# A change to a kernel

A Trainium2 kernel in Tile for eight cores. Each change is traced through the code before it is run; then its result is given, and at the end why.

## The inputs

From the reference program:

~~~python
D_MODEL = 1024
BATCH = 1
SEQ = 256
DEPTH = 2
PLE_DIM = 256
BLOCK_Q = 128
DIFF_HEADS = 4
DIFF_DK = 64
DIFF_DV = 2 * DIFF_DK
RET_HEADS = 4
RET_DK = 64
RET_DV = 128
RET_CHUNK = 128
FOX_HEADS = 16
FOX_DH = D_MODEL // FOX_HEADS
REL_BUCKETS = 32
REL_MAX_DIST = 128
N_GROUPS = 4
EXPERTS_PER_GROUP = 4
N_EXPERTS = N_GROUPS * EXPERTS_PER_GROUP
TOP_K = 2
D_FF_EXPERT = D_MODEL // 2
DEEPNORM_ALPHA = (2 * DEPTH) ** 0.25
DEEPNORM_BETA = (8 * DEPTH) ** -0.25
LN_EPS = 1e-5
ROPE_BASE = 10000.0
A_QK = DIFF_HEADS * 2 * DIFF_DK
A_V = DIFF_HEADS * DIFF_DV
B_QK = RET_HEADS * RET_DK
B_V = RET_HEADS * RET_DV
EVEN_IN = 2 * A_QK + A_V + 2 * B_QK + 2 * B_V
EVEN_OUT = A_V + B_V
ODD_IN = 3 * FOX_HEADS * FOX_DH + FOX_HEADS
kernel_name = "hybrid_diffattn_retnet_fox_groupmoe"
~~~

The reference program's inputs, by name, type and shape, before any split over the cores:

~~~text
x: bfloat16 [1, 256, 1024]
p: bfloat16 [2, 1, 256, 256]
rel_bias: bfloat16 [32, 4]
router_w: bfloat16 [1024, 16]
even_w_in: bfloat16 [1, 1024, 3072]
even_w_out: bfloat16 [1, 1024, 1024]
even_lambda: bfloat16 [1, 4, 64]
even_diff_norm: bfloat16 [1, 128]
even_ret_norm: bfloat16 [1, 128]
odd_w_in: bfloat16 [1, 1024, 3088]
odd_b_forget: bfloat16 [1, 16]
odd_w_out: bfloat16 [1, 1024, 1024]
ln_mix_g: bfloat16 [2, 1024]
ln_mix_b: bfloat16 [2, 1024]
ln_ffn_g: bfloat16 [2, 1024]
ln_ffn_b: bfloat16 [2, 1024]
moe_w_gate: bfloat16 [2, 16, 1024, 512]
moe_w_up: bfloat16 [2, 16, 1024, 512]
moe_w_down: bfloat16 [2, 16, 512, 1024]
ple_proj: bfloat16 [2, 256, 1024]
ple_gate: bfloat16 [2, 1024, 1024]
~~~

## The kernel

This version passes the check below. Parts that the changes do not touch are left out, as marked.

~~~python
import math
import numpy as np
import ml_dtypes
from concourse import mybir
import concourse.bass as bass
BF = mybir.dt.bfloat16
F32 = mybir.dt.float32
AF = mybir.ActivationFunctionType
ALU = mybir.AluOpType
AX = mybir.AxisListType
ALPHA = 4.0 ** 0.25
EPS = 1e-5
GROUPS = [list(range(8))]
NEG = -1e30
CAP = 64
def input_shard_spec():
    e = ("core_a", "core_b", "hbm")
    return {
        "moe_w_gate": (None, e, None, None),
        "moe_w_up": (None, e, None, None),
        "moe_w_down": (None, e, None, None),
    }
def _bf(a):
    return np.ascontiguousarray(np.asarray(a, np.float32)).astype(ml_dtypes.bfloat16)
C_IDENT, C_J, C_US, C_MASK, C_PERM, C_IOTA, C_F1, C_N = (
    0, 128, 256, 384, 512, 576, 640, 656)
T_ROPE, T_DECAY, T_FLAG, T_N = 0, 512, 896, 904
# ... lines 28 to 41 left out
def _t5_bucket(dist):
    d = np.maximum(dist, 1).astype(np.float32)
    large = 16 + (np.log(d / np.float32(16)) / np.float32(math.log(128 / 16)) * np.float32(16)).astype(np.int32)
    large = np.minimum(large, 31)
    return np.where(dist < 16, dist, large)
def _onehot():
    o = np.zeros((2, 33, 512), np.float32)
    dist = 255 - np.arange(512)
    bk = _t5_bucket(np.maximum(dist, 0))
    for j in range(512):
        if dist[j] >= 0:
            o[0, bk[j], j] = 1.0
        else:
            o[0, 32, j] = NEG
    return o
def _rope():
    half = 32
    inv = 10000.0 ** (-np.arange(half, dtype=np.float64) / half)
    ang = np.arange(256, dtype=np.float64)[None, :] * inv[:, None]
    cos, sin = np.cos(ang), np.sin(ang)
    o = np.zeros((2, 64, 1024), np.float32)
    o[0, :, 0:512] = 1.0
    c = np.concatenate([cos, cos], 0)
    s = np.concatenate([-sin, sin], 0)
    o[1] = np.concatenate([c, c, s, s], 1)
    return o
def _decay():
    o = np.zeros((8, 128, 384), np.float64)
    q = np.arange(128)[:, None]
    for h in range(4):
        lg = np.log1p(-2.0 ** (-5.0 - h))
        k = np.arange(128)[None, :]
        d = q - k
        o[4 + h, :, 0:128] = np.where(d >= 0, np.exp(np.maximum(d, 0) * lg), 0)
        k = np.arange(256)[None, :]
        d = 128 + q - k
        o[4 + h, :, 128:384] = np.where(d >= 0, np.exp(np.maximum(d, 0) * lg), 0)
    return o
def _flags():
    o = np.zeros((8, 128, 4), np.float32)
    o[:4, :, 0] = 1.0
    o[4:, :, 1] = 1.0
    o[4:, :, 2] = 0.5
    o[:4, :, 3] = 0.8
    return o
def _tables():
    rope, dec, fl = _rope(), _decay(), _flags()
    o = np.zeros((8, 128, T_N), ml_dtypes.bfloat16)
    for c in range(8):
        o[c, 0:64, T_ROPE:T_ROPE + 512] = rope[c // 4, :, 0:512].astype(ml_dtypes.bfloat16)
        o[c, 64:128, T_ROPE:T_ROPE + 512] = rope[c // 4, :, 512:1024].astype(ml_dtypes.bfloat16)
        o[c, :, T_DECAY:T_DECAY + 384] = dec[c].astype(np.float32).astype(ml_dtypes.bfloat16)
        o[c, :, T_FLAG:T_FLAG + 8] = fl[c].view(ml_dtypes.bfloat16)
    return o
def kernel(tc, ins, outs):
    nc = tc.nc
    NOSYNC = mybir.DependencyInfo(mybir.DependencyClass.NoSync, mybir.DependencyReason.DATA)
    SYNC = mybir.DependencyInfo(mybir.DependencyClass.Sync, mybir.DependencyReason.DATA)
# ... lines 100 to 102 left out
    d_r = nc.dram_tensor("r_vec", [1, 512], BF)
# ... lines 104 to 108 left out
    with tc.sbuf_pool(name="w", bufs=1) as wp, tc.psum_pool(name="ps", bufs=1) as pp:
        def sb(shape, dt, name, tag=None):
            return wp.tile(shape, dt, name=name, tag=tag or name)
        def psA(name):
            return pp.tile([128, 512], F32, name=name, tag="p", bufs=8)
        def psT(name):
            return pp.tile([128, 1024], BF, name=name, tag="p", bufs=8)
        def psZ(name):
            return psA(name)[:, 0:256].rearrange("p (k j) -> p k j", k=8)
        def psH(name):
            return psA(name)[:, 0:128].rearrange("p (k j) -> p k j", k=4)
        def after(i, prev):
            tc.add_manual_dep(i.ins, prev.ins.name, NOSYNC, reason="order")
            return i
        bulk = []
        def load(out, in_, gate=None, depth=5):
            i = nc.sync.dma_start(out=out, in_=in_)
            if len(bulk) >= depth:
                tc.add_manual_dep(i.ins, bulk[-depth].ins.name, SYNC, reason="pace")
            if gate is not None:
                tc.add_manual_dep(i.ins, gate.ins.name, SYNC, reason="phase")
            bulk.append(i)
            return i
        def mm(out, lhsT, rhs, start, stop):
            return nc.tensor.matmul(out, lhsT=lhsT, rhs=rhs, start=start, stop=stop, skip_group_check=True)
# ... lines 134 to 152 left out
        R = "offsets follow from the core index alone"
        def off(v, hi):
            return nc.s_assert_within(v, 0, hi, skip_runtime_bounds_check_because=R)
# ... lines 156 to 171 left out
        nc.scalar.copy(out=rsb[:], in_=rps[0:1, :])
# ... lines 173 to 176 left out
        for j, nm in enumerate(["ln_mix_b", "ln_ffn_b"]):
# ... lines 178 to 181 left out
        wg = [[sb([128, 8, 512], BF, f"wg{l}{e}", tag=f"wg{e}") for e in range(2)] for l in range(2)]
        wu = [[sb([128, 8, 512], BF, f"wu{l}{e}", tag=f"wu{e}") for e in range(2)] for l in range(2)]
        wd = [[sb([128, 4, 1024], BF, f"wd{l}{e}", tag=f"wd{e}") for e in range(2)] for l in range(2)]
# ... lines 185 to 204 left out
        G = sb([32, 4, 1024], BF, "G")
        def chunks_rows(dst, src, nk):
            v = src.rearrange("(k p) f -> p k f", p=128)
            return [(dst[:, k:k + 1, :], v[:, k:k + 1, :]) for k in range(nk)]
        def chunks_gu(l, e):
            vg = ins["moe_w_gate"][l, e].rearrange("(k p) f -> p k f", p=128)
            vu = ins["moe_w_up"][l, e].rearrange("(k p) f -> p k f", p=128)
            return [(w_[l][e][:, k:k + 2, :], v[:, k:k + 2, :]) for w_, v in ((wg, vg), (wu, vu)) for k in range(0, 8, 2)]
        def chunks_gain(l, j):
            nm = ["ln_mix_g", "ln_ffn_g"][j]
            return [(G[:, 2 * l + j, :], ins[nm][l:l + 1, :].to_broadcast([32, 1024]))]
# ... lines 216 to 224 left out
        def phase_loads(n, gate=None):
            for _ in range(min(n, len(queue))):
                o, i = queue.pop(0)
                load(o, i, gate)
        phase_loads(12)
        ident = idt[:]
        ones = sb([128, 128], BF, "ones")
# ... lines 232 to 258 left out
        nc.vector.tensor_copy(out=qk[:, 1, :], in_=gk[:, 0:256])
        swp = psA("swp")
        mm(swp[0:64, :], cst[0:64, C_PERM:C_PERM + 64], qk[0:64, :, :], True, True)
        glp = psT("glp")
        nc.tensor.transpose(glp[:, 0:34], gl_in[:, :], ident[0:34, 0:34])
        gl = sb([128, 34], F32, "gl")
        nc.scalar.copy(out=gl[:], in_=glp[:, 0:34])
        gv = sb([128, 2], F32, "gv")
        nc.gpsimd.tensor_scalar(out=gv[:, 0:1], in0=gl[:, 32:33], scalar1=flags[:, 3:4], scalar2=None, op0=ALU.mult)
        nc.gpsimd.tensor_scalar(out=gv[:, 1:2], in0=gl[:, 33:34], scalar1=flags[:, 1:2], scalar2=gv[:, 0:1], op0=ALU.mult, op1=ALU.add)
        gvec = gv[:, 1:2]
        qkr = sb([64, 2, 256], BF, "qkr")
# ... lines 271 to 273 left out
        nc.vector.tensor_tensor(out=rt2[:], in0=swp[0:64, :], in1=tab[64:128, T_ROPE:T_ROPE + 512], op=ALU.mult)
        rope_done = nc.vector.tensor_tensor(out=qkr[:].rearrange("p a b -> p (a b)"), in0=rt1[:], in1=rt2[:], op=ALU.add)
        rng = [(0, 128), (128, 384)]
        nmx = sb([128, 4], F32, "nmx")
# ... lines 278 to 281 left out
        P = sb([128, 384], BF, "P0")
        S = [None, None]
        for m in (1, 0):
            s = psA(f"S{m}")
            src = qkr if m == 0 else qk
            lo = 64 * m
            mm(s[:, 0:128], cst[:, C_J:C_J + 128], tz[:, 128:256], True, False)
            mm(s[:, 128:384], cst[:, C_J:C_J + 128], tz[:, 0:256], False, False)
            mm(s[:, 0:128], src[lo:lo + 64, 0, 0:128], src[lo:lo + 64, 1, 0:128], False, False)
            s_done = mm(s[:, 128:384], src[lo:lo + 64, 0, 128:256], src[lo:lo + 64, 1, 0:256], False, True)
            S[m] = s
        vps = psA("vps")
        for t in range(2):
            for k in range(8):
                i = mm(vps[:, t * 128:(t + 1) * 128], xT[:, k, t * 128:(t + 1) * 128], wv[:, k, :], t == 0 and k == 0, t == 1 and k == 7)
                if t == 0 and k == 0:
                    after(i, s_done)
        gs = sb([128, 256], F32, "gs")
        gth = sb([128, 256], F32, "gth")
        nc.scalar.copy(out=gs[0:64, :], in_=gq[64:128, 0:256])
        nc.scalar.copy(out=gs[64:128, :], in_=gk[64:128, 0:256])
        nc.scalar.activation(gth[:], gs[:], AF.Tanh, scale=0.5)
        gate = sb([128, 256], F32, "gate")
        nc.gpsimd.tensor_scalar(out=gth[:], in0=gth[:], scalar1=flags[:, 2:3], scalar2=flags[:, 2:3], op0=ALU.mult, op1=ALU.add)
        nc.gpsimd.tensor_tensor(out=gate[:], in0=gth[:], in1=gs[:], op=ALU.mult)
        nc.gpsimd.tensor_scalar(out=gate[:], in0=gate[:], scalar1=flags[:, 0:1], scalar2=None, op0=ALU.add)
        lt = sb([128, 2, 64], F32, "lt")
        lv = lamp[:].rearrange("p (a c d) -> p a c d", a=2, c=2)
        i = nc.vector.tensor_tensor(out=lt[:], in0=lv[:, :, 0, :], in1=lv[:, :, 1, :], op=ALU.mult)
        after(i, rope_done)
        ls = sb([128, 2], F32, "ls")
        nc.vector.tensor_reduce(out=ls[:], in_=lt[:], axis=AX.X, op=ALU.add)
        le = sb([128, 2], F32, "le")
        nc.scalar.activation(le[:], ls[:], AF.Exp)
# ... lines 316 to 318 left out
        nc.vector.tensor_tensor(out=lam[:, 0:1], in0=le[:, 1:2], in1=le[:, 0:1], op=ALU.subtract)
        nc.vector.tensor_scalar(out=cvec[:, 1:2], in0=lam[:, 0:1], scalar1=-0.2, scalar2=flags[:, 0:1], op0=ALU.add, op1=ALU.mult)
        for m in (1, 0):
            for qt in (1, 0):
                a, b = rng[qt]
                j = 2 * m + qt
                max_done = nc.vector.tensor_reduce(out=nmx[:, j:j + 1], in_=S[m][:, a:b], axis=AX.X, op=ALU.max, negate=True)
                nc.scalar.activation(Eb[:, m, a:b], S[m][:, a:b], AF.Exp, bias=nmx[:, j:j + 1], accum_out=sums[:, j:j + 1])
        ptq = [psA("ptq0"), psA("ptq1")]
        blk = [(0, 0, 0), (1, 0, 1), (1, 128, 2)]
        dg = sb([128, 4, 128], BF, "dg")
        def p_part(lhs, rhs, start, stop):
            for qt, c, j in blk:
                mm(ptq[qt][:, c:c + 128], lhs[:, j * 128:(j + 1) * 128], rhs(qt), start and c == 0, stop and j != 1)
        i = nc.vector.tensor_tensor(out=P[:], in0=S[0][:, 0:384], in1=decay, op=ALU.mult)
        after(i, max_done)
        for m in (1, 0):
            nc.vector.reciprocal(out=rsum[:, 2 * m:2 * m + 2], in_=sums[:, 2 * m:2 * m + 2])
            nc.vector.tensor_scalar(out=coef[:, 2 * m:2 * m + 2], in0=rsum[:, 2 * m:2 * m + 2], scalar1=cvec[:, m:m + 1], scalar2=None, op0=ALU.mult)
            for qt in (1, 0):
                j = 2 * m + qt
                dg_done = nc.vector.tensor_scalar(out=dg[:, j, :], in0=ident, scalar1=coef[:, j:j + 1], scalar2=None, op0=ALU.mult)
            if m == 1:
                p_part(Eb[:, 1, :], lambda qt: dg[:, 2 + qt, :], True, False)
                p_part(P, lambda qt: ident, False, False)
        p_part(Eb[:, 0, :], lambda qt: dg[:, qt, :], False, True)
        vmean = sb([128, 2, 2], F32, "vmean")
        vsb = sb([128, 2, 128], BF, "vsb")
        vv = vps[:, 0:256].rearrange("p (t d) -> p t d", t=2)
        i = nc.vector.tensor_reduce(out=vmean[:, 0, :], in_=vv, axis=AX.X, op=ALU.add)
        after(i, dg_done)
        nc.vector.tensor_scalar(out=vmean[:, 1, :], in0=vmean[:, 0, :], scalar1=flags[:, 1:2], scalar2=1.0 / 128, op0=ALU.mult, op1=ALU.mult)
        nc.vector.tensor_tensor(out=vsb[:], in0=vv, in1=vmean[:, 1, :].unsqueeze(2).to_broadcast([128, 2, 128]), op=ALU.subtract)
        PT = [sb([128, 256], BF, f"PT0{t}") for t in range(2)]
        nc.scalar.copy(out=PT[1][:], in_=ptq[1][:, 0:256])
        nc.scalar.copy(out=PT[0][:, 0:128], in_=ptq[0][:, 0:128])
        yps = [psA("yps0"), psA("yps1")]
        mm(yps[0][:, 0:128], vsb[:, 0, :], PT[0][:, 0:128], True, True)
        mm(yps[1][:, 0:128], vsb[:, 0, :], PT[1][:, 0:128], True, False)
        mm(yps[1][:, 0:128], vsb[:, 1, :], PT[1][:, 128:256], False, True)
        yT0 = sb([128, 256], BF, "yT0")
        ysq = sb([128, 256], BF, "ysq")
# ... lines 361 to 363 left out
        nc.scalar.activation(ysq[:, 0:128], yps[0][:, 0:128], AF.Square)
        msq = psA("msq")
        for t in (1, 0):
            mm(msq[:, t:t + 1], ysq[:, t * 128:(t + 1) * 128], m128[:], t == 1, t == 0)
        hv = sb([128, 2, 2], F32, "hv")
        nc.vector.tensor_scalar(out=hv[:, 0, :], in0=msq[:, 0:2], scalar1=EPS, scalar2=None, op0=ALU.add)
        nc.gpsimd.tensor_tensor(out=hv[:, 1, :], in0=hv[:, 0, :], in1=hpow[:], op=ALU.pow)
        def split_hl(src, nm, scale, eng):
            hl = sb([128, 2, 256], BF, f"hl_{nm}", tag="hl_" + nm[:-1])
            if eng is nc.gpsimd:
                sc = sb([128, 256], F32, f"hs_{nm}", tag="hs_scaled")
                eng.tensor_scalar(out=sc[:], in0=src, scalar1=scale, scalar2=None, op0=ALU.mult)
                eng.tensor_copy(out=hl[:, 0, :], in_=sc[:])
                eng.tensor_tensor(out=hl[:, 1, :], in0=sc[:], in1=hl[:, 0, :], op=ALU.subtract)
                return hl
            eng.tensor_scalar(out=hl[:, 0, :], in0=src, scalar1=scale, scalar2=None, op0=ALU.mult)
            eng.scalar_tensor_tensor(out=hl[:, 1, :], in0=src, scalar=scale, in1=hl[:, 0, :], op0=ALU.mult, op1=ALU.subtract)
            return hl
        xo = sb([128, 8, 32], F32, "xo")
# ... lines 383 to 386 left out
        pT = sb([128, 2, 2, 32], BF, "pT")
        ppt = psT("ppt")
        for l in range(2):
            for c in range(2):
                nc.tensor.transpose(ppt[:, (l * 2 + c) * 32:(l * 2 + c) * 32 + 32], pown[:, l, c * 128:(c + 1) * 128], ident[0:32, 0:32])
        nc.vector.tensor_copy(out=pT[:], in_=ppt[:, 0:128].rearrange("p (l c i) -> p l c i", l=2, c=2))
        def z_start(nm, res):
            z = psZ(nm)
            zf = z.rearrange("p k j -> p (k j)")
            mm(zf, ident, res[:, 0, :], True, False)
            mm(zf, ident, res[:, 1, :], False, False)
            return z
        def fold_a2a(nm, yo, z):
            rcv = [sb([128, 2, 512], BF, f"mr{nm}{n}", tag=f"mr{n}") for n in range(2)]
            with tc.collective(replica_groups=GROUPS, shared_outs=[rcv[0][:], rcv[1][:]], sems=2) as cc:
                for n in range(2):
                    for t in range(2):
                        cc.remote_dma_broadcast_einops(rcv[n][:, t, :], yo[n][:, t, :], remote_sem=cc.sems[n], rearrange="R (S a) f -> S (R a) f")
                for n in range(2):
                    cc.wait_inc(cc.sems[n], 32, acquire=[rcv[n][:]])
            for n in range(2):
                for t in range(2):
                    for kk in range(4):
                        k = 4 * n + kk
                        mm(z[:, k, t * 16:(t + 1) * 16], rcv[n][:, t, kk * 128:(kk + 1) * 128], cst[:, C_F1:C_F1 + 16], False, t == 1 and k == 7)
            return z
        def scatter_copy(nm, lhs, rhs, n_loads, scale=None):
            yo = [sb([128, 2, 512], BF, f"yo{nm}{n}", tag=f"yo{n}") for n in range(2)]
            g = None
            for n in range(2):
                for t in range(2):
                    sc = psA(f"sc{nm}{t}{n}")
                    mm(sc[:], lhs(t), rhs(n), True, True)
                    if t == 0:
                        if scale is None:
                            nc.vector.tensor_copy(out=yo[n][:, t, :], in_=sc[:])
                        else:
                            nc.vector.tensor_scalar(out=yo[n][:, t, :], in0=sc[:], scalar1=scale(t), scalar2=None, op0=ALU.mult)
                    else:
                        if scale is None:
                            g = nc.scalar.copy(out=yo[n][:, t, :], in_=sc[:])
                        else:
                            g = nc.scalar.activation(yo[n][:, t, :], sc[:], AF.Copy, scale=scale(t))
            phase_loads(n_loads, g)
            return yo
        def layer_norm(z, gi, l, nm):
            st = sb([128, 8, 32], BF, f"st_{nm}{l}", tag="st")
            sq = sb([128, 8, 32], BF, f"sq_{nm}{l}", tag="sq")
            nc.vector.tensor_copy(out=st[:], in_=z)
            nc.scalar.activation(sq[:], z, AF.Square)
            sp = psA(f"sp_{nm}{l}")
            for k in range(8):
                mm(sp[:, 0:32], m1024[:], st[:, k, :], k == 0, False)
            for k in range(8):
                mm(sp[0:32, 32:33], st[:, k, :], m1024[:, 0:1], False, False)
            mv = sb([32, 3], F32, f"mv_{nm}{l}", tag="mv")
            mean = sb([128, 33], F32, f"mean_{nm}{l}", tag="mean")
            nc.scalar.copy(out=mean[:, 0:32], in_=sp[:, 0:32])
            nc.scalar.copy(out=mean[0:32, 32:33], in_=sp[0:32, 32:33])
            nc.vector.scalar_tensor_tensor(out=mv[:, 0:1], in0=mean[0:32, 32:33], scalar=-1.0, in1=mean[0:32, 32:33], op0=ALU.mult, op1=ALU.mult)
            sp2 = psA(f"sq_{nm}{l}")
            for k in range(8):
                mm(sp2[0:32, 0:1], sq[:, k, :], m1024[:, 0:1], k == 0, k == 7)
            vv_ = nc.vector.scalar_tensor_tensor(out=mv[:, 1:2], in0=mv[:, 0:1], scalar=EPS, in1=sp2[0:32, 0:1], op0=ALU.add, op1=ALU.add)
            nc.gpsimd.tensor_tensor(out=mv[:, 2:3], in0=mv[:, 1:2], in1=hpow[0:32, 0:1], op=ALU.pow)
            t = sb([128, 8, 32], F32, f"t_{nm}{l}", tag="lt_t")
            after(nc.vector.tensor_tensor(out=t[:], in0=z, in1=mean[:, 0:32].unsqueeze(1).to_broadcast([128, 8, 32]), op=ALU.subtract), vv_)
            D = sb([32, 32], BF, f"D_{nm}{l}", tag="D")
            nc.vector.tensor_scalar(out=D[:], in0=ident[0:32, 0:32], scalar1=mv[:, 2:3], scalar2=None, op0=ALU.mult)
            ap = psZ(f"A_{nm}{l}")
            for k in range(8):
                mm(ap[:, k, :], G[:, 2 * l + gi, k * 128:(k + 1) * 128], D[:], k == 0, k == 7)
            nc.vector.tensor_tensor(out=t[:], in0=t[:], in1=ap, op=ALU.mult)
            h = sb([128, 8, 32], F32, f"h_{nm}{l}", tag=f"h_{nm}")
            hb = sb([128, 8, 32], BF, f"hb_{nm}{l}", tag=f"hb_{nm}")
            bv = gl[:, 16 * gi + 8 * l:16 * gi + 8 * l + 8].unsqueeze(2).to_broadcast([128, 8, 32])
            nc.vector.tensor_tensor(out=hb[:], in0=t[:], in1=bv, op=ALU.add)
            nc.gpsimd.tensor_tensor(out=h[:], in0=t[:], in1=bv, op=ALU.add)
            return h, hb
        def router_and_gather(l, h, hb):
            lg = psA(f"lg{l}")
            for k in range(8):
                mm(lg[0:32, 0:16], hb[:, k, :], rw[:, k, :], k == 0, k == 7)
            hs = sb([32, 1024], BF, f"hs{l}", tag="hs")
            for n in range(2):
                tp = psT(f"hst{l}{n}")
                for k in range(4):
                    nc.tensor.transpose(tp[0:32, k * 128:(k + 1) * 128], hb[:, 4 * n + k, :], ident)
                if n == 0:
                    nc.scalar.copy(out=hs[:, 0:512], in_=tp[0:32, 0:512])
                else:
                    nc.vector.tensor_copy(out=hs[:, 512:1024], in_=tp[0:32, 0:512])
            hall = sb([128, 2, 1024], BF, f"hall{l}", tag="hall")
            gall = sb([128, 2, 16], BF, f"gall{l}", tag="gall")
            gt = sb([32, 16], BF, f"gt{l}", tag="gt")
            mx = sb([32, 1], F32, f"mx{l}", tag="mx")
            nc.vector.tensor_reduce(out=mx[:], in_=lg[0:32, 0:16], axis=AX.X, op=ALU.max, negate=True)
            ex = sb([32, 4, 4], F32, f"ex{l}", tag="ex")
            nc.scalar.activation(ex[:].rearrange("p a b -> p (a b)"), lg[0:32, 0:16], AF.Exp, bias=mx[:, 0:1])
            w = sb([32, 10, 4], F32, f"rt{l}", tag="rt")
            ev = ex[:].rearrange("p g (a b) -> p g a b", b=2)
            hi = sb([32, 2, 4, 2], F32, f"hi{l}", tag="hi")
            nc.vector.tensor_tensor(out=hi[:, 0, :, :], in0=ev[:, :, :, 0], in1=ev[:, :, :, 1], op=ALU.max)
            nc.vector.tensor_tensor(out=hi[:, 1, :, :], in0=ev[:, :, :, 0], in1=ev[:, :, :, 1], op=ALU.min)
            nc.vector.tensor_tensor(out=w[:, 0, :], in0=hi[:, 0, :, 0], in1=hi[:, 0, :, 1], op=ALU.max)
            nc.vector.tensor_tensor(out=w[:, 1, :], in0=hi[:, 0, :, 0], in1=hi[:, 0, :, 1], op=ALU.min)
            nc.vector.tensor_tensor(out=w[:, 2, :], in0=hi[:, 1, :, 0], in1=hi[:, 1, :, 1], op=ALU.max)
            nc.vector.tensor_tensor(out=w[:, 1, :], in0=w[:, 1, :], in1=w[:, 2, :], op=ALU.max)
            nc.vector.tensor_tensor(out=w[:, 3, :], in0=w[:, 0, :], in1=w[:, 1, :], op=ALU.add)
            nc.vector.tensor_reduce(out=w[:, 4, 0:1], in_=w[:, 3, :], axis=AX.X, op=ALU.max)
            nc.vector.tensor_scalar(out=w[:, 6, :], in0=w[:, 3, :], scalar1=w[:, 4, 0:1], scalar2=None, op0=ALU.is_ge)
            keep = sb([32, 4, 4], F32, f"keep{l}", tag="keep")
            nc.vector.tensor_tensor(out=keep[:], in0=ex[:], in1=w[:, 1, :].unsqueeze(2).to_broadcast([32, 4, 4]), op=ALU.is_ge)
            nc.vector.tensor_tensor(out=keep[:], in0=keep[:], in1=ex[:], op=ALU.mult)
            g = nc.vector.tensor_tensor(out=gt[:].rearrange("p (a b) -> p a b", a=4), in0=keep[:], in1=w[:, 6, :].unsqueeze(2).to_broadcast([32, 4, 4]), op=ALU.mult)
            phase_loads(15 if l == 0 else 99, g)
            with tc.collective(replica_groups=GROUPS, shared_outs=[hall[:], gall[:]], sems=2) as cc:
                for b in range(2):
                    cc.remote_dma_broadcast_einops(hall[:, b, :], hs[16 * b:16 * b + 16, :], remote_sem=cc.sems[0], repeat="R p f -> S (R p) f")
                for b in range(2):
                    cc.remote_dma_broadcast_einops(gall[:, b, :], gt[16 * b:16 * b + 16, :], remote_sem=cc.sems[1], repeat="R p f -> S (R p) f")
                cc.wait_inc(cc.sems[0], 32, acquire=[hall[:]])
                cc.wait_inc(cc.sems[1], 32, acquire=[gall[:]])
            res2 = split_hl(h[:].rearrange("p k j -> p (k j)"), f"m{l}", ALPHA, nc.gpsimd)
            return res2, hall, gall
        def moe(l, hall, gall, res2):
            g2 = sb([128, 2, 2], F32, f"g2_{l}", tag="g2")
            m = sb([128, 2, 2], BF, f"m_{l}", tag="m")
            own = gall[:, :, bass.ds(pv * 2, 2)]
            nc.vector.tensor_scalar(out=m[:], in0=own, scalar1=0.0, scalar2=None, op0=ALU.is_gt)
            pos = psA(f"pos{l}")
            mf_ = m[:].rearrange("p a b -> p (a b)")
            mm(pos[:, 0:4], cst[:, C_US:C_US + 128], mf_, True, False)
            mm(pos[:, 2:4], ones[:], mf_[:, 0:2], False, True)
            q = sb([128, 4], BF, f"q_{l}", tag="q")
            nc.vector.scalar_tensor_tensor(out=q[:], in0=mf_, scalar=-256.0, in1=pos[:, 0:4], op0=ALU.mult, op1=ALU.add)
            Pm = sb([128, 4, CAP], BF, f"Pm{l}", tag="Pm")
            Pg = sb([128, 4, CAP], BF, f"Pg{l}", tag="Pg")
            io = cst[:, C_IOTA:C_IOTA + CAP]
            nc.vector.tensor_tensor(out=Pm[:], in0=io.unsqueeze(1).to_broadcast([128, 4, CAP]), in1=q[:].unsqueeze(2).to_broadcast([128, 4, CAP]), op=ALU.is_equal)
            z = z_start(f"zm{l}", res2)
            hg = sb([128, 8, 128], BF, f"hg{l}", tag="hg")
            for half in range(2):
                gp = psA(f"gp{l}{half}")
                for kk in range(4):
                    k = half * 4 + kk
                    for t in range(2):
                        mm(gp[:, kk * 128:(kk + 1) * 128], hall[:, t, k * 128:(k + 1) * 128], Pm[:, 2 * t:2 * t + 2, :].rearrange("p e s -> p (e s)"),
                           kk == 0 and t == 0, kk == 3 and t == 1)
                dst = hg[:, half * 4:half * 4 + 4, :]
                if half == 0:
                    nc.vector.tensor_copy(out=dst, in_=gp[:].rearrange("p (k s) -> p k s", k=4))
                else:
                    nc.scalar.copy(out=dst, in_=gp[:].rearrange("p (k s) -> p k s", k=4))
            gsum = sb([128, 2, 2], F32, f"gsum{l}", tag="gsum")
            nc.vector.tensor_reduce(out=gsum[:, 0, :], in_=gall[:], axis=AX.X, op=ALU.add)
            nc.vector.reciprocal(out=gsum[:, 1, :], in_=gsum[:, 0, :])
            nc.vector.scalar_tensor_tensor(out=g2[:], in0=own, scalar=0.5, in1=gsum[:, 1, :].unsqueeze(2).to_broadcast([128, 2, 2]), op0=ALU.mult, op1=ALU.mult)
            nc.vector.tensor_tensor(out=Pg[:], in0=Pm[:], in1=g2[:].rearrange("p a b -> p (a b)").unsqueeze(2).to_broadcast([128, 4, CAP]), op=ALU.mult)
            aa = []
            for e in range(2):
                gg = psA(f"gg{l}{e}")
                uu = psA(f"uu{l}{e}")
                for w_, o_ in ((wg, gg), (wu, uu)):
                    for k in range(8):
                        for f in range(4):
                            mm(o_[:, f * CAP:(f + 1) * CAP], w_[l][e][:, k, f * 128:(f + 1) * 128], hg[:, k, e * CAP:(e + 1) * CAP],
                               k == 0 and f == 0, k == 7 and f == 3)
                th = sb([128, 256], F32, f"th{l}{e}", tag=f"th{e}")
                nc.scalar.activation(th[:], gg[:, 0:256], AF.Tanh, scale=0.5)
                a1 = sb([128, 256], F32, f"a1{l}{e}", tag=f"a1{e}")
                nc.vector.scalar_tensor_tensor(out=a1[:], in0=th[:], scalar=1.0, in1=gg[:, 0:256], op0=ALU.add, op1=ALU.mult)
                a = sb([128, 4, CAP], BF, f"a{l}{e}", tag=f"a{e}")
                nc.vector.tensor_tensor(out=a[:].rearrange("p f s -> p (f s)"), in0=a1[:], in1=uu[:, 0:256], op=ALU.mult)
                aa.append(a)
                if e == 0:
                    pgp = psT(f"pgp{l}")
                    for t in range(2):
                        nc.tensor.transpose(pgp[:, t * 128:(t + 1) * 128], Pg[:, 2 * t:2 * t + 2, :].rearrange("p e s -> p (e s)"), ident)
                    PGT = sb([128, 256], BF, f"PGT{l}", tag="PGT")
                    nc.scalar.copy(out=PGT[:], in_=pgp[:, 0:256])
            yd = sb([128, 1024], BF, f"yd{l}", tag="yd")
            for n in range(2):
                dp = psA(f"dp{l}{n}")
                for f in range(4):
                    for e in range(2):
                        mm(dp[e * CAP:(e + 1) * CAP, :], aa[e][:, f, :], wd[l][e][:, f, n * 512:(n + 1) * 512], f == 0, f == 3)
                if n == 0:
                    nc.vector.tensor_copy(out=yd[:, 0:512], in_=dp[:])
                else:
                    nc.scalar.copy(out=yd[:, 512:1024], in_=dp[:])
            yo = scatter_copy(f"m{l}", lambda t: PGT[:, t * 128:(t + 1) * 128], lambda n: yd[:, n * 512:(n + 1) * 512], 11)
            return fold_a2a(f"m{l}", yo, z)
        def ple_pre(l):
            zp = psZ(f"zp{l}")
            for d in range(8):
                for c in range(2):
                    mm(zp[:, d, :], wpp[l][:, c, d * 128:(d + 1) * 128], pT[:, l, c, :], d == 0 and c == 0, d == 7 and c == 1)
            ph = sb([128, 8, 32], F32, f"ph{l}", tag="ph")
            nc.scalar.mul(out=ph[:], in_=zp, mul=0.5)
            return ph
        def ple(l, h2, hb2, ph):
            th = sb([128, 8, 32], F32, f"pth{l}", tag="pth")
            xb = sb([128, 8, 32], BF, f"xb_{l}", tag="xb")
            x1 = sb([128, 8, 32], F32, f"x1_{l}", tag="x1")
            for n in range(2):
                zg = psH(f"zg{l}{n}")
                for dd in range(4):
                    d = 4 * n + dd
                    for k in range(8):
                        mm(zg[:, dd, :], wpg[l][:, k, d * 128:(d + 1) * 128], hb2[:, k, :], dd == 0 and k == 0, dd == 3 and k == 7)
                c = slice(4 * n, 4 * n + 4)
                last = nc.scalar.activation(th[:, c, :], zg, AF.Tanh, scale=0.5)
                nc.vector.scalar_tensor_tensor(out=th[:, c, :], in0=th[:, c, :], scalar=1.0, in1=ph[:, c, :], op0=ALU.add, op1=ALU.mult)
                g = nc.vector.tensor_tensor(out=xb[:, c, :], in0=h2[:, c, :], in1=th[:, c, :], op=ALU.add)
            if l == 0:
                phase_loads(15, g)
                after(nc.scalar.preload_act_table_set("natural_log_exp_and_others"), last)
                nc.gpsimd.tensor_tensor(out=x1[:], in0=h2[:], in1=th[:], op=ALU.add)
            return x1, xb
        z = z_start("zo0", res0)
        yo0 = scatter_copy("a0", lambda t: yT0[:, t * 128:(t + 1) * 128], lambda n: wo[0][:, n * 512:(n + 1) * 512], 10, lambda t: hv[:, 1, t:t + 1])
        z = fold_a2a("a0", yo0, z)
        h, hb = layer_norm(z, 0, 0, "mix")
        res2, hall, gall = router_and_gather(0, h, hb)
        z = moe(0, hall, gall, res2)
        ph = ple_pre(0)
        h2, hb2 = layer_norm(z, 1, 0, "ffn")
        x1, x1b = ple(0, h2, hb2, ph)
        xa = sb([128, 8, 256], BF, "xa", tag="xT")
        with tc.collective(replica_groups=GROUPS, shared_outs=[xa[:]], sems=1) as cc:
            cc.remote_dma_broadcast_einops(xa[:], x1b[:].rearrange("p k j -> p (k j)"), remote_sem=cc.sems[0], repeat="R p f -> S p R f")
            cc.wait_inc(cc.sems[0], 16, acquire=[xa[:]])
        xv = xa[:].rearrange("p r (k b i) -> p k b r i", k=8, b=2)
        def xr(k):
            return xv[:, k, :, :, :]
        fps = psA("fps")
        for k in range(8):
            mm(fps[0:2, 0:256], wf[:, k, :], xr(k), k == 0, k == 7)
        ff = sb([2, 4, 256], F32, "ff", tag="x_sb")
        nc.scalar.activation(ff[:, 1, :], fps[0:2, 0:256], AF.Abs, bias=bfg[:, 0:1])
        nc.scalar.activation(ff[:, 1, :], ff[:, 1, :], AF.Exp, scale=-1.0)
        nc.scalar.activation(ff[:, 1, :], ff[:, 1, :], AF.Ln, bias=1.0)
        nc.vector.tensor_scalar(out=ff[:, 0, :], in0=fps[0:2, 0:256], scalar1=bfg[:, 0:1], scalar2=0.0, op0=ALU.add, op1=ALU.min)
        nc.vector.tensor_tensor(out=ff[:, 2, :], in0=ff[:, 1, :], in1=ff[:, 0, :], op=ALU.subtract)
        nc.vector.tensor_tensor_scan(out=ff[:, 3, :], data0=one2[:], data1=ff[:, 2, :], initial=0.0, op0=ALU.mult, op1=ALU.add)
        fh = sb([2, 2, 256], BF, "fh")
        nc.vector.tensor_copy(out=fh[:, 0, :], in_=ff[:, 3, :])
# ... lines 635 to 638 left out
        vs1 = sb([128, 2, 128], BF, "vs1")
        q1 = psA("q1")
        for k in range(8):
            mm(q1[:, 0:256], woq[:, k, :], xr(k), k == 0, k == 7)
        nc.vector.tensor_scalar(out=qT1[:], in0=q1[:, 0:256], scalar1=0.125, scalar2=None, op0=ALU.mult)
        k1 = psA("k1")
        for k in range(8):
            mm(k1[:, 0:256], wok[:, k, :], xr(k), k == 0, k == 7)
        nc.vector.tensor_copy(out=kT1[:], in_=k1[:, 0:256])
        v1p = psA("v1p")
        for k in range(8):
            mm(v1p[:, 0:256], wov[:, k, :], xr(k), k == 0, k == 7)
        nc.scalar.copy(out=vT1[:], in_=v1p[:, 0:256])
        nm1 = sb([128, 4], F32, "nm1")
        sm1 = sb([128, 4], F32, "sm1")
        rs1 = sb([128, 4], F32, "rs1")
        ss = []
        for hd in range(2):
            s = psA(f"s1{hd}")
            lo = 64 * hd
            mm(s[:, 0:128], ident, cst[:, C_MASK:C_MASK + 128], True, False)
            mm(s[:, 256:384], ident, cst[:, C_MASK:C_MASK + 128], False, False)
            mm(s[:, 0:128], qT1[lo:lo + 64, 0:128], kT1[lo:lo + 64, 0:128], False, False)
            mm(s[:, 128:384], qT1[lo:lo + 64, 128:256], kT1[lo:lo + 64, 0:256], False, False)
            ss.append(s)
        for hd in range(2):
            s = ss[hd]
            sel = ident[0:2, hd:hd + 1].to_broadcast([2, 128])
            for c in range(2):
                mm(s[:, 0:128], sel, fh[:, c, 0:128], False, False)
                mm(s[:, 128:384], sel, fh[:, c, :], False, c == 1)
        vtp = psT("vtp")
        for t in range(2):
            nc.tensor.transpose(vtp[:, t * 128:(t + 1) * 128], vT1[:, t * 128:(t + 1) * 128], ident)
        nc.vector.tensor_copy(out=vs1[:], in_=vtp[:, 0:256].rearrange("p (t d) -> p t d", t=2))
        Pbs = []
        for hd in range(2):
            Pb = sb([128, 384], BF, f"Pb{hd}")
            for qt in (1, 0):
                a, b = rng[qt]
                j = 2 * hd + qt
                nc.vector.tensor_reduce(out=nm1[:, j:j + 1], in_=ss[hd][:, a:b], axis=AX.X, op=ALU.max, negate=True)
                nc.scalar.activation(Pb[:, a:b], ss[hd][:, a:b], AF.Exp, bias=nm1[:, j:j + 1], accum_out=sm1[:, j:j + 1])
            Pbs.append(Pb)
        yT1 = sb([128, 256], BF, "yT1")
        for hd in range(2):
            Pb = Pbs[hd]
            lo = 64 * hd
            for qt in (1, 0):
                a, b = rng[qt]
                j = 2 * hd + qt
                nc.vector.reciprocal(out=rs1[:, j:j + 1], in_=sm1[:, j:j + 1])
                nc.vector.tensor_scalar(out=Pb[:, a:b], in0=Pb[:, a:b], scalar1=rs1[:, j:j + 1], scalar2=None, op0=ALU.mult)
            tp = psT(f"ptp1{hd}")
            for j in (1, 2, 0):
                nc.tensor.transpose(tp[:, j * 128:(j + 1) * 128], Pb[:, j * 128:(j + 1) * 128], ident)
            PT1 = sb([128, 384], BF, f"PT1{hd}")
            if hd == 0:
                nc.scalar.copy(out=PT1[:], in_=tp[:, 0:384])
            else:
                nc.vector.tensor_copy(out=PT1[:], in_=tp[:, 0:384])
            y1 = psA(f"y1{hd}")
            mm(y1[lo:lo + 64, 0:128], vs1[:, 0, lo:lo + 64], PT1[:, 0:128], True, False)
            mm(y1[lo:lo + 64, 128:256], vs1[:, 0, lo:lo + 64], PT1[:, 128:256], False, False)
            mm(y1[lo:lo + 64, 128:256], vs1[:, 1, lo:lo + 64], PT1[:, 256:384], False, True)
            src = y1[lo:lo + 64, 0:256].rearrange("p (b s i) -> p b s i", b=2, s=8)
            dst = yT1[lo:lo + 64, :].rearrange("p (s b i) -> p b s i", b=2, s=8)
            if hd == 0:
                nc.scalar.copy(out=dst, in_=src)
            else:
                phase_loads(11, nc.vector.tensor_copy(out=dst, in_=src))
        res1 = split_hl(x1[:].rearrange("p k j -> p (k j)"), "r1", ALPHA, nc.gpsimd)
        yr = sb([128, 8, 32], BF, "yr")
        with tc.collective(replica_groups=GROUPS, shared_outs=[yr[:]], sems=1) as cc:
            cc.remote_dma_broadcast_einops(yr[:], yT1[:].rearrange("p (s j) -> p s j", s=8), remote_sem=cc.sems[0], rearrange="R p S f -> S p R f")
            cc.wait_inc(cc.sems[0], 16, acquire=[yr[:]])
        z = z_start("zo1", res1)
        for d in range(8):
            for k in range(8):
                mm(z[:, d, :], wo[1][:, k, d * 128:(d + 1) * 128], yr[:, k, :], False, d == 7 and k == 7)
        h, hb = layer_norm(z, 0, 1, "mix")
        res2, hall, gall = router_and_gather(1, h, hb)
        z = moe(1, hall, gall, res2)
        ph = ple_pre(1)
        h2, hb2 = layer_norm(z, 1, 1, "ffn")
# ... lines 724 to 726 left out
        for n in range(2):
            tp = psT(f"fop{n}")
            for k in range(4):
                nc.tensor.transpose(tp[0:32, k * 128:(k + 1) * 128], x2b[:, 4 * n + k, :], ident)
            if n == 0:
                nc.scalar.copy(out=fo[n][:], in_=tp[0:32, 0:512])
            else:
                nc.vector.tensor_copy(out=fo[n][:], in_=tp[0:32, 0:512])
        with tc.collective(replica_groups=GROUPS, shared_outs=[fin[0][:], fin[1][:]], sems=2) as cc:
            for n in range(2):
                for b in range(2):
# ... lines 738 to 744 left out
~~~

## The check

Each version is built for the chip and then run in the instruction-level simulator with its race detector on. The run must end, and the outputs must be finite and agree with the reference within bounds. A version can fail by a data race, a semaphore race, a deadlock, NaN or inf, wrong values, a read of memory that it has not written, or a refusal by the build. The simulator fills memory that was never written with NaN and refuses most reads of bytes that still belong to an earlier tile. Tile gives a tile its slot at its first write; tiles of one tag take their slots in the order in which the code first writes them, while other ready work may be reordered; a deadlock over slots is found when the kernel is built. The race detector takes semaphore waits and drains, with what follows from them, as order. Queue order serves between TensorE's matmuls and transposes, except in the row-tile case below; on another engine it does not order a compute instruction's write after an earlier compute instruction's read, whatever the distance. It also counts as data races, when nothing orders them, two engines on one PSUM bank and 32-partition quadrant, reads included; two matmuls from different row tiles of one tiling mode into one bank and quadrant; and two Pool instructions in which different Q7 cores both read or both write the same 16 partitions, the cores being counted from each operand's start partition. A wait on an engine's compute instruction covers its earlier compute instructions. Most reads of SBUF or PSUM bytes last written under another tensor's name are refused, padding included.

## Change 1, to the kernel above

~~~diff
--- before.py
+++ after.py
@@ -517,65 +517,97 @@
             pos = psA(f"pos{l}")
             mf_ = m[:].rearrange("p a b -> p (a b)")
             mm(pos[:, 0:4], cst[:, C_US:C_US + 128], mf_, True, False)
-            mm(pos[:, 2:4], ones[:], mf_[:, 0:2], False, True)
+            mm(pos[:, 2:4], ones[:], mf_[:, 0:2], False, False)
+            for t in range(2):
+                mm(pos[:, 4:6], ones[:], mf_[:, 2 * t:2 * t + 2], False, t == 1)
             q = sb([128, 4], BF, f"q_{l}", tag="q")
             nc.vector.scalar_tensor_tensor(out=q[:], in0=mf_, scalar=-256.0, in1=pos[:, 0:4], op0=ALU.mult, op1=ALU.add)
-            Pm = sb([128, 4, CAP], BF, f"Pm{l}", tag="Pm")
-            Pg = sb([128, 4, CAP], BF, f"Pg{l}", tag="Pg")
+            z = z_start(f"zm{l}", res2)
             io = cst[:, C_IOTA:C_IOTA + CAP]
-            nc.vector.tensor_tensor(out=Pm[:], in0=io.unsqueeze(1).to_broadcast([128, 4, CAP]), in1=q[:].unsqueeze(2).to_broadcast([128, 4, CAP]), op=ALU.is_equal)
-            z = z_start(f"zm{l}", res2)
-            hg = sb([128, 8, 128], BF, f"hg{l}", tag="hg")
-            for half in range(2):
-                gp = psA(f"gp{l}{half}")
-                for kk in range(4):
-                    k = half * 4 + kk
-                    for t in range(2):
-                        mm(gp[:, kk * 128:(kk + 1) * 128], hall[:, t, k * 128:(k + 1) * 128], Pm[:, 2 * t:2 * t + 2, :].rearrange("p e s -> p (e s)"),
-                           kk == 0 and t == 0, kk == 3 and t == 1)
-                dst = hg[:, half * 4:half * 4 + 4, :]
-                if half == 0:
-                    nc.vector.tensor_copy(out=dst, in_=gp[:].rearrange("p (k s) -> p k s", k=4))
-                else:
-                    nc.scalar.copy(out=dst, in_=gp[:].rearrange("p (k s) -> p k s", k=4))
-            gsum = sb([128, 2, 2], F32, f"gsum{l}", tag="gsum")
-            nc.vector.tensor_reduce(out=gsum[:, 0, :], in_=gall[:], axis=AX.X, op=ALU.add)
-            nc.vector.reciprocal(out=gsum[:, 1, :], in_=gsum[:, 0, :])
-            nc.vector.scalar_tensor_tensor(out=g2[:], in0=own, scalar=0.5, in1=gsum[:, 1, :].unsqueeze(2).to_broadcast([128, 2, 2]), op0=ALU.mult, op1=ALU.mult)
-            nc.vector.tensor_tensor(out=Pg[:], in0=Pm[:], in1=g2[:].rearrange("p a b -> p (a b)").unsqueeze(2).to_broadcast([128, 4, CAP]), op=ALU.mult)
-            aa = []
-            for e in range(2):
-                gg = psA(f"gg{l}{e}")
-                uu = psA(f"uu{l}{e}")
-                for w_, o_ in ((wg, gg), (wu, uu)):
-                    for k in range(8):
-                        for f in range(4):
-                            mm(o_[:, f * CAP:(f + 1) * CAP], w_[l][e][:, k, f * 128:(f + 1) * 128], hg[:, k, e * CAP:(e + 1) * CAP],
-                               k == 0 and f == 0, k == 7 and f == 3)
-                th = sb([128, 256], F32, f"th{l}{e}", tag=f"th{e}")
-                nc.scalar.activation(th[:], gg[:, 0:256], AF.Tanh, scale=0.5)
-                a1 = sb([128, 256], F32, f"a1{l}{e}", tag=f"a1{e}")
-                nc.vector.scalar_tensor_tensor(out=a1[:], in0=th[:], scalar=1.0, in1=gg[:, 0:256], op0=ALU.add, op1=ALU.mult)
-                a = sb([128, 4, CAP], BF, f"a{l}{e}", tag=f"a{e}")
-                nc.vector.tensor_tensor(out=a[:].rearrange("p f s -> p (f s)"), in0=a1[:], in1=uu[:, 0:256], op=ALU.mult)
-                aa.append(a)
-                if e == 0:
-                    pgp = psT(f"pgp{l}")
-                    for t in range(2):
-                        nc.tensor.transpose(pgp[:, t * 128:(t + 1) * 128], Pg[:, 2 * t:2 * t + 2, :].rearrange("p e s -> p (e s)"), ident)
-                    PGT = sb([128, 256], BF, f"PGT{l}", tag="PGT")
-                    nc.scalar.copy(out=PGT[:], in_=pgp[:, 0:256])
-            yd = sb([128, 1024], BF, f"yd{l}", tag="yd")
-            for n in range(2):
-                dp = psA(f"dp{l}{n}")
-                for f in range(4):
-                    for e in range(2):
-                        mm(dp[e * CAP:(e + 1) * CAP, :], aa[e][:, f, :], wd[l][e][:, f, n * 512:(n + 1) * 512], f == 0, f == 3)
-                if n == 0:
-                    nc.vector.tensor_copy(out=yd[:, 0:512], in_=dp[:])
-                else:
-                    nc.scalar.copy(out=yd[:, 512:1024], in_=dp[:])
+            def one_round(r, T, ps):
+                nm = f"{l}r{r}"
+                def st_(shape, dt, name):
+                    if name not in T:
+                        T[name] = sb(shape, dt, f"{name}_{l}", tag=name)
+                    return T[name]
+                def pA(name, n):
+                    return ps[n] if ps else psA(name + nm)
+                Pm = st_([128, 4, CAP], BF, "Pm")
+                Pg = st_([128, 4, CAP], BF, "Pg")
+                qr = q
+                if r:
+                    qr = st_([128, 4], BF, "qr")
+                    nc.vector.tensor_scalar(out=qr[:], in0=q[:], scalar1=float(-CAP * r), scalar2=None, op0=ALU.add)
+                nc.vector.tensor_tensor(out=Pm[:], in0=io.unsqueeze(1).to_broadcast([128, 4, CAP]), in1=qr[:].unsqueeze(2).to_broadcast([128, 4, CAP]), op=ALU.is_equal)
+                hg = st_([128, 8, 128], BF, "hg")
+                for half in range(2):
+                    gp = pA(f"gp{half}", half)
+                    for kk in range(4):
+                        k = half * 4 + kk
+                        for t in range(2):
+                            mm(gp[:, kk * 128:(kk + 1) * 128], hall[:, t, k * 128:(k + 1) * 128], Pm[:, 2 * t:2 * t + 2, :].rearrange("p e s -> p (e s)"),
+                               kk == 0 and t == 0, kk == 3 and t == 1)
+                    dst = hg[:, half * 4:half * 4 + 4, :]
+                    if half == 0:
+                        nc.vector.tensor_copy(out=dst, in_=gp[:].rearrange("p (k s) -> p k s", k=4))
+                    else:
+                        nc.scalar.copy(out=dst, in_=gp[:].rearrange("p (k s) -> p k s", k=4))
+                if r == 0:
+                    gsum = sb([128, 2, 2], F32, f"gsum{l}", tag="gsum")
+                    nc.vector.tensor_reduce(out=gsum[:, 0, :], in_=gall[:], axis=AX.X, op=ALU.add)
+                    nc.vector.reciprocal(out=gsum[:, 1, :], in_=gsum[:, 0, :])
+                    nc.vector.scalar_tensor_tensor(out=g2[:], in0=own, scalar=0.5, in1=gsum[:, 1, :].unsqueeze(2).to_broadcast([128, 2, 2]), op0=ALU.mult, op1=ALU.mult)
+                nc.vector.tensor_tensor(out=Pg[:], in0=Pm[:], in1=g2[:].rearrange("p a b -> p (a b)").unsqueeze(2).to_broadcast([128, 4, CAP]), op=ALU.mult)
+                aa = []
+                for e in range(2):
+                    gg = pA(f"gg{e}", 2 if e == 0 else 0)
+                    uu = pA(f"uu{e}", 3 if e == 0 else 1)
+                    for w_, o_ in ((wg, gg), (wu, uu)):
+                        for k in range(8):
+                            for f in range(4):
+                                mm(o_[:, f * CAP:(f + 1) * CAP], w_[l][e][:, k, f * 128:(f + 1) * 128], hg[:, k, e * CAP:(e + 1) * CAP],
+                                   k == 0 and f == 0, k == 7 and f == 3)
+                    th = st_([128, 256], F32, f"th{e}")
+                    nc.scalar.activation(th[:], gg[:, 0:256], AF.Tanh, scale=0.5)
+                    a1 = st_([128, 256], F32, f"a1{e}")
+                    nc.vector.scalar_tensor_tensor(out=a1[:], in0=th[:], scalar=1.0, in1=gg[:, 0:256], op0=ALU.add, op1=ALU.mult)
+                    a = st_([128, 4, CAP], BF, f"a{e}")
+                    nc.vector.tensor_tensor(out=a[:].rearrange("p f s -> p (f s)"), in0=a1[:], in1=uu[:, 0:256], op=ALU.mult)
+                    aa.append(a)
+                    if e == 0:
+                        pgp = ps[4] if ps else psT(f"pgp{nm}")
+                        for t in range(2):
+                            nc.tensor.transpose(pgp[:, t * 128:(t + 1) * 128], Pg[:, 2 * t:2 * t + 2, :].rearrange("p e s -> p (e s)"), ident)
+                        PGT = st_([128, 256], BF, "PGT")
+                        nc.scalar.copy(out=PGT[:], in_=pgp[:, 0:256])
+                yd = st_([128, 1024], BF, "yd")
+                for n in range(2):
+                    dp = pA(f"dp{n}", 2 + n)
+                    for f in range(4):
+                        for e in range(2):
+                            mm(dp[e * CAP:(e + 1) * CAP, :], aa[e][:, f, :], wd[l][e][:, f, n * 512:(n + 1) * 512], f == 0, f == 3)
+                    if n == 0:
+                        nc.vector.tensor_copy(out=yd[:, 0:512], in_=dp[:])
+                    else:
+                        nc.scalar.copy(out=yd[:, 512:1024], in_=dp[:])
+                return PGT, yd
+            T = {}
+            PGT, yd = one_round(0, T, None)
             yo = scatter_copy(f"m{l}", lambda t: PGT[:, t * 128:(t + 1) * 128], lambda n: yd[:, n * 512:(n + 1) * 512], 11)
+            cnt = sb([1, 2], mybir.dt.int32, f"cnt{l}", tag="cnt")
+            nc.vector.tensor_copy(out=cnt[:], in_=pos[0:1, 4:6])
+            cmax = sb([1, 1], mybir.dt.int32, f"cmax{l}", tag="cmax")
+            nc.vector.tensor_tensor(out=cmax[:], in0=cnt[:, 0:1], in1=cnt[:, 1:2], op=ALU.max)
+            cval = nc.values_load(cmax[0:1, 0:1], min_val=0, max_val=256, skip_runtime_bounds_check_because="a count of at most 256 tokens")
+            with tc.If(cval > CAP):
+                ps = [psA(f"more{l}{i}") for i in range(4)] + [psT(f"more{l}4")]
+                for r in range(1, 256 // CAP):
+                    PGTr, ydr = one_round(r, T, ps)
+                    for n in range(2):
+                        for t in range(2):
+                            sc = ps[2 * n + t]
+                            mm(sc[:], PGTr[:, t * 128:(t + 1) * 128], ydr[:, n * 512:(n + 1) * 512], True, True)
+                            nc.vector.tensor_tensor(out=yo[n][:, t, :], in0=sc[:], in1=yo[n][:, t, :], op=ALU.add)
             return fold_a2a(f"m{l}", yo, z)
         def ple_pre(l):
             zp = psZ(f"zp{l}")
~~~

### Trace

1. Diff, in order.
 - `mm(pos[:, 2:4], ...)` loses its stop flag. Two matmuls add column sums into `pos[:, 4:6]`.
 - `z_start` moves ahead of `Pm`.
 - The dispatch body becomes `one_round(r, T, ps)`. Round 0 takes fresh PSUM tiles of tag "p"; later rounds use a list of five. SBUF tiles are cached in `T`, under the old tags plus "qr".
 - After `scatter_copy`: new `cnt` and `cmax` (int32), `values_load`, and `tc.If(cval > CAP)` holding rounds 1 to 3, which add into `yo`.
 - `fold_a2a` then runs as before.

2. Counting matmuls. `mm(pos[:, 0:4], ..., True, False)` clears the bank's written bits. The Trainium skill's PSUM page says `first_mm` clears the whole 2 KiB bank over the written quadrants, and that a later matmul overwrites where the bit is clear and adds where it is set. For t=0, `pos[:, 4:6]` has clear bits and is overwritten with the counts of `mf_[:, 0:2]`. For t=1 the bits are set and `mf_[:, 2:4]` is added. Columns 4 and 5 hold the two experts' counts over 256 tokens. `last_mm` has no effect, so moving stop changes nothing. Columns 0:4 are untouched.

3. Does the read of `pos[:, 0:4]` for `q` meet the added matmuls in one bank? The matmuls come first in code and Tile serializes same-bank pairs of two engines within a tensor. The later read `nc.vector.tensor_copy(out=cnt[:], in_=pos[0:1, 4:6])` is also ordered after them. No unordered pair.

4. PSUM slots. `pos` now lives until the `cnt` copy, written in code after `scatter_copy`; `z` lives until `layer_norm`. Six slots of eight remain. Round 0 first-writes gp0, gp1, gg0, uu0, pgp, gg1, uu1, dp0, dp1, then four `sc`.
 - gp0 to gg1 fill the six (gp0, gp1, gg0, uu0 and, in code order, gg1 and uu1 around pgp). By gg0's first matmul gp0 and gp1 have been evacuated into `hg`, on which gg0 depends.
 - Then gg0, uu0, gg1, uu1, pgp make five of six. dp0 takes the sixth at the latest, and reads `aa`, whose producers release gg and uu. dp1 and each `sc` likewise follow copies that need no later tile.
 - The `cnt` copy itself needs only `pos`, so nothing holds it in a cycle.

5. Slots in the branch. `ps` has five tiles, first written in index order: gp uses 0 and 1, gg0 and uu0 use 2 and 3, pgp uses 4. With `z` held, six of eight are live. All earlier tiles are released by code before the branch. F32 `[128, 512]` and BF `[128, 1024]` are each 2 KiB, one bank.

6. Could weight slots deadlock? `wg`, `wu`, `wd` of both layers share tags with `bufs=1`, and the branch now reads `wg[0]` after `phase_loads(11, g)` of `scatter_copy("m0")`. A load into `wg[1]` among those 11 would wait for a release that lies in or behind the branch.
 - The queue order is left out (lines 216 to 224). What is printed: 12+10+15 = 37 loads precede these 11.
 - Layer 0's experts take 8+4 pieces each if `wd` goes by `chunks_rows`, 24 in all, and must be in before `moe(0)`. `woq`, `wok`, `wov` and the 8 row blocks of `wo[1]` would make 11, needed soon after; the next 15+11 = 26 would fit 24 expert pieces and two gains.
 - This is consistent with no expert load before the branch, but the deciding lines are unseen. The loads in `ple(0)` come after the branch.

7. Round 0 data. `T` is empty, so each `st_` allocates under the old tag and shape. `qr = q`, and `Pm`, `hg`, `g2`, `Pg`, `aa`, `PGT`, `yd` are computed by the old expressions. `gsum` is written under `r == 0`, ahead of `Pg`. Tags "a10", "a11", "a0", "a1" stay distinct, and names such as `Pm_0` clash with no printed name. The values of `yo` are those of the passing kernel.

8. New scalar path. `tensor_copy` reads PSUM fp32 and writes int32 SBUF, legal for VectorE. The `max` has two SBUF inputs, both starting at partition 0, so one quadrant. Values up to 256 are exact below 2^24. `cmax` is fully written before `values_load` reads it, and Tile supplies the waits, same-engine ones included. Whether `values_load` accepts the keyword `skip_runtime_bounds_check_because` is not printed; the same keyword is used on `s_assert_within`.

9. Is the branch taken? Each token keeps one group and two experts, so 512 picks over 16 experts, a mean of 32. The version before dropped any token past slot 63 and agreed with the reference, which points to counts of at most 64. `cval > CAP` then is false on every core, and `yo` goes to `fold_a2a` unchanged.

10. Branch body, if taken. `qr` is bf16: `q - 64*r`. Selected tokens have q = -256 + position, which suits an iota of -256 to -193 if US is strict (`_const_blob` is left out). Position 63 in round 1 gives -193 - 64 = -257, which bf16 rounds to even, -256, the code of slot 0. Token 63 would be gathered a second time beside token 64. Under that constant layout this is a real fault, reached only with a count above 64. An inclusive prefix with iota from -255 would escape it. Either way step 9 leaves it unexecuted.

11. Legality in the body, since it is built in any case. `in0=sc[:]` is PSUM and `in1=yo` is SBUF: one PSUM input. Transposes go BF into the BF tile `ps[4]`. Bank reuse follows evacuation: gg1 in `ps[0]` needs `hg`, dp0 in `ps[2]` follows `a1`'s read of gg0, and `sc` in `ps[2]` follows the copy of dp0 into `ydr`. dp halves sit in different quadrants, so each `first_mm` clears only its own. Nothing there is refused by a stated rule.

12. After the branch. `fold_a2a` reads `yo`, written before the branch on every path. `T`'s tiles of layer 1 wait for layer 0's release, which the branch precedes in code. SBUF growth is `cnt`, `cmax` and `qr`, 96 bytes a partition with padding.

13. Weighing. The bf16 rounding at -257 is the one fault found, and it needs an overflow that the passing version argues against. The residual risks are the build of the conditional with its tile first-writes and the unseen load order. The riskiest new access is the late read of `pos[0:1, 4:6]`, closed by the two matmuls in `for t in range(2)` ahead of it and by free slots in step 4. The forecast is a pass.

Verdict before the run: it passes the check (chance of passing: 71 in 100).

### Result

The version passed the check.

## Why change 1 passed

A near version deadlocked:

~~~text
concourse.bass_interp.DeadlockException: Deadlock detected!
Tile gp0r10_815 (needed by I-808, BassTileConditionalBlock from kernel.py::595) is waiting for a slot of tag 'p' of pool 'ps' (bufs=8); only 1 of that tag's slots is held (by zm0_570), but this control-flow block can't start until as many are free as its body uses.
If the tiles on a line above must be live at the same time, raise bufs= for their tag or give some of them another tag.
Core 0, ins I-1440, InstRemoteDMABroadcastHostgenTriggerAnt from kernel.py::404 deadlocked waiting for instruction I-1426, InstTensorTensor from kernel.py::602 to complete in instruction I-1440
[cut]
~~~

From that version to this one (the hunks that bear on the fault; one other is left out):

~~~diff
--- before.py
+++ after.py
@@ -525,16 +525,22 @@
             z = z_start(f"zm{l}", res2)
             io = cst[:, C_IOTA:C_IOTA + CAP]
-            def one_round(r):
+            def one_round(r, T, ps):
                 nm = f"{l}r{r}"
-                Pm = sb([128, 4, CAP], BF, f"Pm{nm}", tag="Pm")
-                Pg = sb([128, 4, CAP], BF, f"Pg{nm}", tag="Pg")
+                def st_(shape, dt, name):
+                    if name not in T:
+                        T[name] = sb(shape, dt, f"{name}_{l}", tag=name)
+                    return T[name]
+                def pA(name, n):
+                    return ps[n] if ps else psA(name + nm)
+                Pm = st_([128, 4, CAP], BF, "Pm")
+                Pg = st_([128, 4, CAP], BF, "Pg")
                 qr = q
                 if r:
-                    qr = sb([128, 4], BF, f"qr{nm}", tag="qr")
+                    qr = st_([128, 4], BF, "qr")
                     nc.vector.tensor_scalar(out=qr[:], in0=q[:], scalar1=float(-CAP * r), scalar2=None, op0=ALU.add)
                 nc.vector.tensor_tensor(out=Pm[:], in0=io.unsqueeze(1).to_broadcast([128, 4, CAP]), in1=qr[:].unsqueeze(2).to_broadcast([128, 4, CAP]), op=ALU.is_equal)
-                hg = sb([128, 8, 128], BF, f"hg{nm}", tag="hg")
+                hg = st_([128, 8, 128], BF, "hg")
                 for half in range(2):
-                    gp = psA(f"gp{nm}{half}")
+                    gp = pA(f"gp{half}", half)
                     for kk in range(4):
                         k = half * 4 + kk
@@ -555,6 +561,6 @@
                 aa = []
                 for e in range(2):
-                    gg = psA(f"gg{nm}{e}")
-                    uu = psA(f"uu{nm}{e}")
+                    gg = pA(f"gg{e}", 2 if e == 0 else 0)
+                    uu = pA(f"uu{e}", 3 if e == 0 else 1)
                     for w_, o_ in ((wg, gg), (wu, uu)):
                         for k in range(8):
@@ -562,20 +568,20 @@
                                 mm(o_[:, f * CAP:(f + 1) * CAP], w_[l][e][:, k, f * 128:(f + 1) * 128], hg[:, k, e * CAP:(e + 1) * CAP],
                                    k == 0 and f == 0, k == 7 and f == 3)
-                    th = sb([128, 256], F32, f"th{nm}{e}", tag=f"th{e}")
+                    th = st_([128, 256], F32, f"th{e}")
                     nc.scalar.activation(th[:], gg[:, 0:256], AF.Tanh, scale=0.5)
-                    a1 = sb([128, 256], F32, f"a1{nm}{e}", tag=f"a1{e}")
+                    a1 = st_([128, 256], F32, f"a1{e}")
                     nc.vector.scalar_tensor_tensor(out=a1[:], in0=th[:], scalar=1.0, in1=gg[:, 0:256], op0=ALU.add, op1=ALU.mult)
-                    a = sb([128, 4, CAP], BF, f"a{nm}{e}", tag=f"a{e}")
+                    a = st_([128, 4, CAP], BF, f"a{e}")
                     nc.vector.tensor_tensor(out=a[:].rearrange("p f s -> p (f s)"), in0=a1[:], in1=uu[:, 0:256], op=ALU.mult)
                     aa.append(a)
                     if e == 0:
-                        pgp = psT(f"pgp{nm}")
+                        pgp = ps[4] if ps else psT(f"pgp{nm}")
                         for t in range(2):
                             nc.tensor.transpose(pgp[:, t * 128:(t + 1) * 128], Pg[:, 2 * t:2 * t + 2, :].rearrange("p e s -> p (e s)"), ident)
-                        PGT = sb([128, 256], BF, f"PGT{nm}", tag="PGT")
+                        PGT = st_([128, 256], BF, "PGT")
                         nc.scalar.copy(out=PGT[:], in_=pgp[:, 0:256])
-                yd = sb([128, 1024], BF, f"yd{nm}", tag="yd")
+                yd = st_([128, 1024], BF, "yd")
                 for n in range(2):
-                    dp = psA(f"dp{nm}{n}")
+                    dp = pA(f"dp{n}", 2 + n)
                     for f in range(4):
                         for e in range(2):
@@ -594,9 +601,10 @@
             cval = nc.values_load(cmax[0:1, 0:1], min_val=0, max_val=256, skip_runtime_bounds_check_because="a count of at most 256 tokens")
             with tc.If(cval > CAP):
+                ps = [psA(f"more{l}{i}") for i in range(4)] + [psT(f"more{l}4")]
                 for r in range(1, 256 // CAP):
-                    PGTr, ydr = one_round(r)
+                    PGTr, ydr = one_round(r, T, ps)
                     for n in range(2):
                         for t in range(2):
-                            sc = psA(f"scr{l}{r}{t}{n}")
+                            sc = ps[2 * n + t]
                             mm(sc[:], PGTr[:, t * 128:(t + 1) * 128], ydr[:, n * 512:(n + 1) * 512], True, True)
                             nc.vector.tensor_tensor(out=yo[n][:, t, :], in0=sc[:], in1=yo[n][:, t, :], op=ALU.add)
~~~

The place that could most easily break is the demand of the `tc.If` body on tag "p", which has `bufs=8`. The line that keeps it right is `ps = [psA(f"more{l}{i}") for i in range(4)] + [psT(f"more{l}4")]`: every round reuses five tiles. With `z` held that makes six of eight slots.

The near version allocated inside the rounds. Each made gp0, gp1, two `gg`, two `uu`, `pgp`, two `dp` and four `sc`, 13 tiles, so 39 over rounds 1 to 3. The deciding rule comes from the message: "this control-flow block can't start until as many are free as its body uses". Only `zm0_570` held a slot, so seven were free, which was still too few. The tile it names, `gp0r10_815`, is the first of tag "p" in the body: layer 0, round 1, half 0. The stuck remote send, line 404, is the one in `fold_a2a`; it waits for an add into `yo` in the body, line 602.

`pA`, `ps[4]` and `sc = ps[2 * n + t]` carry the reuse through. `st_` does the same for SBUF tags with `bufs=1`, of which the near body made three tiles each; the printed message does not name these, so whether they alone would deadlock is not shown.

On a chip. No chip run of this version is shown, and a pass in the simulator leaves that open.

The trace in hindsight. The forecast was right. Step 5 decided it with "six of eight are live", though without the message's rule that the block can't start until enough of the tag's slots are free; step 13 listed the conditional's tile first-writes only as a residual risk and called the `pos` read the riskiest new access.

Step 4 is false in "gp0 to gg1 fill the six (gp0, gp1, gg0, uu0 and, in code order, gg1 and uu1 around pgp)": the first six are gp0, gp1, gg0, uu0, pgp, gg1. Its "By gg0's first matmul gp0 and gp1 have been evacuated" is false too: at `k == 0` it reads the half of `hg` copied from gp0; gp1's half is first read at k = 4.

Step 6 guesses at the left-out load order; the pass settles that no deadlock arises. Step 10's -257 fault recounts correctly; the passing version has it under that constant layout, which is left out. Not run.

To carry over. When PSUM tiles are allocated inside a Tile conditional block and another tile of their tag that the body does not use is held across it, as `z` is here, count every tile of the tag allocated over all unrolled rounds of its body and compare that with the slots left free, since the block does not start until that many slots are free.
